# Prefetch of the attention phase's first keys, queries and mask from the tail of the HGRN phase, with an SBUF layout to match

A Trainium2 kernel in raw Bass, reviewed for correctness before it was run.

## The reference

~~~python
import jax, jax.numpy as jnp
from jax import lax
import numpy as np
D_MODEL = 1024
BATCH = 1
SEQ = 2048
DEPTH = 1
CHUNK = 64
QBLOCK = 128
EPS = 1e-6
D_MIX_A = D_MODEL
HGRN_EXPAND = 128
HGRN_HEADS = D_MIX_A // HGRN_EXPAND
HGRN_DK = HGRN_EXPAND
HGRN_DV = D_MIX_A // HGRN_HEADS
D_MIX_B = D_MODEL
SB_HEAD_DIM = 64
SB_HEADS = D_MIX_B // SB_HEAD_DIM
D_MIX = D_MIX_A + D_MIX_B
IN_WIDTHS = (HGRN_HEADS * HGRN_DK, HGRN_HEADS * HGRN_DK, D_MIX_A, D_MIX_A,
             D_MIX_B, D_MIX_B, D_MIX_B, D_MIX_B)
D_IN = sum(IN_WIDTHS)
IN_OFFSETS = tuple(int(v) for v in np.cumsum(IN_WIDTHS)[:-1])
kernel_name = "hybrid_hgrn2_stickbreaking_adaln_trunk"
def rms_norm(x, g):
    xf = x.astype(jnp.float32)
    y = xf * lax.rsqrt(jnp.mean(xf * xf, axis=-1, keepdims=True) + EPS)
    return (y * g.astype(jnp.float32)).astype(x.dtype)
def hgrn2_mixer(q, f_logit, i, lb):
    bsz, seq = q.shape[0], q.shape[1]
    n_chunks = seq // CHUNK
    q = jax.nn.silu(q.astype(jnp.float32))
    fl = f_logit.astype(jnp.float32)
    lb = lb.astype(jnp.float32)
    log_f = jnp.logaddexp(jnp.log(lb), jnp.log1p(-lb) + jax.nn.log_sigmoid(fl))
    k = (1.0 - lb) * jax.nn.sigmoid(-fl)
    def to_chunks(t, d):
        return t.reshape(bsz, n_chunks, CHUNK, HGRN_HEADS, d).transpose(1, 0, 3, 2, 4)
    qc = to_chunks(q, HGRN_DK)
    kc = to_chunks(k, HGRN_DK)
    ic = to_chunks(i.astype(jnp.float32), HGRN_DV)
    bc = jnp.cumsum(to_chunks(log_f, HGRN_DK), axis=3)
    causal = jnp.tril(jnp.ones((CHUNK, CHUNK), dtype=bool))[:, :, None]
    def step(state, xs):
        q_, k_, i_, b_ = xs
        diff = b_[:, :, :, None, :] - b_[:, :, None, :, :]
        decay = jnp.where(causal, jnp.exp(jnp.where(causal, diff, 0.0)), 0.0)
        scores = jnp.einsum('bhtd,bhsd,bhtsd->bhts', q_, k_, decay)
        b_last = b_[:, :, -1, :]
        o = (jnp.einsum('bhts,bhsv->bhtv', scores, i_)
             + jnp.einsum('bhtd,bhdv->bhtv', q_ * jnp.exp(b_), state))
        k_dec = k_ * jnp.exp(b_last[:, :, None, :] - b_)
        state = jnp.exp(b_last)[..., None] * state + jnp.einsum('bhsd,bhsv->bhdv', k_dec, i_)
        return state, o
    s0 = jnp.zeros((bsz, HGRN_HEADS, HGRN_DK, HGRN_DV), jnp.float32)
    _, o = lax.scan(step, s0, (qc, kc, ic, bc))
    return o.transpose(1, 0, 3, 2, 4).reshape(bsz, seq, HGRN_HEADS, HGRN_DV)
def stick_breaking_attention(q, k, v):
    seq = q.shape[1]
    scale = SB_HEAD_DIM ** -0.5
    qh = q.astype(jnp.float32).transpose(0, 2, 1, 3)
    kh = k.astype(jnp.float32).transpose(0, 2, 1, 3)
    vh = v.astype(jnp.float32).transpose(0, 2, 1, 3)
    outs = []
    for nb in range(seq // QBLOCK):
        t0, t1 = nb * QBLOCK, (nb + 1) * QBLOCK
        z = jnp.einsum('bhtd,bhsd->bhts', qh[:, :, t0:t1], kh[:, :, :t1]) * scale
        mask = jnp.arange(t1)[None, :] < (t0 + jnp.arange(QBLOCK))[:, None]
        log_keep = jnp.where(mask, jax.nn.log_sigmoid(-z), 0.0)
        rc = lax.cumsum(log_keep, axis=3, reverse=True)
        after = jnp.concatenate([rc[..., 1:], jnp.zeros_like(rc[..., :1])], axis=-1)
        w = jnp.where(mask, jnp.exp(jax.nn.log_sigmoid(z) + after), 0.0)
        outs.append(jnp.einsum('bhts,bhsd->bhtd', w, vh[:, :, :t1]))
    o = jnp.concatenate(outs, axis=2)
    return o.transpose(0, 2, 1, 3)
def setup_inputs(seed: int = 0) -> dict:
    key = jax.random.key(seed)
    ks = jax.random.split(key, 12)
    f32 = jnp.float32
    x = jax.random.normal(ks[0], (BATCH, SEQ, D_MODEL), f32)
    c = jax.random.normal(ks[1], (BATCH, D_MODEL), f32)
    w_ada = jax.random.normal(ks[2], (DEPTH, D_MODEL, 3 * D_MODEL), f32) * (0.5 * D_MODEL ** -0.5)
    b_ada = jax.random.normal(ks[3], (DEPTH, 3 * D_MODEL), f32) * 0.01
    norm_g = 1.0 + 0.01 * jax.random.normal(ks[4], (DEPTH, D_MODEL), f32)
    w_in = jax.random.normal(ks[5], (DEPTH, D_MODEL, D_IN), f32) * D_MODEL ** -0.5
    lb_logits = jax.random.normal(ks[6], (DEPTH, HGRN_HEADS * HGRN_DK), f32)
    hgrn_norm_g = 1.0 + 0.01 * jax.random.normal(ks[7], (DEPTH, HGRN_DV), f32)
    sb_norm_g = 1.0 + 0.01 * jax.random.normal(ks[8], (DEPTH, SB_HEAD_DIM), f32)
    w_out = jax.random.normal(ks[9], (DEPTH, D_MIX, D_MODEL), f32) * D_MIX ** -0.5
    final_g = 1.0 + 0.01 * jax.random.normal(ks[10], (D_MODEL,), f32)
    return {"x": x, "c": c, "w_ada": w_ada, "b_ada": b_ada, "norm_g": norm_g,
            "w_in": w_in, "lb_logits": lb_logits, "hgrn_norm_g": hgrn_norm_g,
            "sb_norm_g": sb_norm_g, "w_out": w_out, "final_g": final_g}
def reference(x, c, w_ada, b_ada, norm_g, w_in, lb_logits, hgrn_norm_g, sb_norm_g, w_out, final_g):
    bsz, seq = x.shape[0], x.shape[1]
    lb_cum = jnp.cumsum(jax.nn.softmax(lb_logits.astype(jnp.float32), axis=0), axis=0)
    lower_bounds = lb_cum - lb_cum[0:1]
    c_act = jax.nn.silu(c)
    for layer in range(DEPTH):
        mod = c_act @ w_ada[layer] + b_ada[layer]
        shift, scale, gate = jnp.split(mod, 3, axis=-1)
        h = rms_norm(x, norm_g[layer]) * (1.0 + scale[:, None, :]) + shift[:, None, :]
        u = h @ w_in[layer]
        a_q, a_f, a_i, a_g, b_q, b_k, b_v, b_g = jnp.split(u, IN_OFFSETS, axis=-1)
        o_a = hgrn2_mixer(a_q, a_f, a_i, lower_bounds[layer])
        o_a = rms_norm(o_a, hgrn_norm_g[layer]).reshape(bsz, seq, D_MIX_A)
        o_a = (o_a * jax.nn.silu(a_g.astype(jnp.float32))).astype(x.dtype)
        o_b = stick_breaking_attention(b_q.reshape(bsz, seq, SB_HEADS, SB_HEAD_DIM),
                                       b_k.reshape(bsz, seq, SB_HEADS, SB_HEAD_DIM),
                                       b_v.reshape(bsz, seq, SB_HEADS, SB_HEAD_DIM))
        o_b = rms_norm(o_b, sb_norm_g[layer]).reshape(bsz, seq, D_MIX_B)
        o_b = (o_b * jax.nn.silu(b_g.astype(jnp.float32))).astype(x.dtype)
        y = jnp.concatenate([o_a, o_b], axis=-1) @ w_out[layer]
        x = x + gate[:, None, :] * y
    return rms_norm(x, final_g)
_drawn_inputs = setup_inputs
def setup_inputs(seed=0):
    import zlib
    import numpy as np
    out = dict(_drawn_inputs(seed))
    spreads = {}
    factors = {'b_ada': 7.178, 'norm_g': 8.0, 'hgrn_norm_g': 8.0, 'sb_norm_g': 8.0, 'final_g': 5.845}
    for name, (base, spread) in spreads.items():
        noise = np.random.default_rng([zlib.crc32(name.encode()), seed]).standard_normal(out[name].shape)
        drawn = base * np.exp(spread * noise) if base else spread * noise
        out[name] = __import__('jax').numpy.asarray(drawn.astype(out[name].dtype))
    for name, factor in factors.items():
        out[name] = (out[name] * factor).astype(out[name].dtype)
    return out
~~~

## The kernel before

This version passed the check below.

Parts that the change does not touch are left out, as marked.

~~~python
from contextlib import ExitStack
import concourse.bass as bass
from concourse import mybir
F32 = mybir.dt.float32
F32R = mybir.dt.float32r
I32 = mybir.dt.int32
BF16 = mybir.dt.bfloat16
ALU = mybir.AluOpType
ACT = mybir.ActivationFunctionType
AX = mybir.AxisListType
P = 128
D = 1024
SEQ = 2048
KD = D // P
TB = SEQ // P
TG = SEQ // 512
EPS = 1e-6
GH = 8
GD = 128
SH = 16
SD = 64
NHEAD = GH + SH
WC = 256
NCH = 8 * D // WC
CH_T = D // WC
KO = 2 * D // P
KH = KD // 2
NP7 = 7
HALF = SEQ // 2
NLEV = 8
NPRED = 6
class Mem:
    def __init__(self, nc, stack):
        self.nc, self.stack = nc, stack
    def sb(self, name, shape, dt=F32):
        return self.stack.enter_context(self.nc.sbuf_tensor(name, shape, dt))
    def ps(self, name, shape):
        return self.stack.enter_context(self.nc.psum_tensor(name, shape, F32))
    def sem(self, name):
        return self.stack.enter_context(self.nc.semaphore(name))
def condition(nc, io, keep, pt, sv_rows, h_scr):
    with ExitStack() as stack:
        m = Mem(nc, stack)
        AC = 256
# ... lines 45 to 265 left out
H_READY = {1: 4, 5: 8, 2: 12, 4: 16}
# ... lines 267 to 322 left out
W_PIECES = [(0, 1), (1, 5), (5, 7)]
W_ROUND = {0: 1, 2: 2, 1: 3}
# ... lines 325 to 345 left out
PROJ = [("gq", True, 0), ("gf", True, 1), ("sq", True, 4), ("sk", True, 5),
        ("gi", False, 2), ("gg", False, 3), ("sv", False, 6), ("sg", False, 7)]
def project(nc, io, keep, pt, scr, h_scr):
    with ExitStack() as stack:
# ... lines 350 to 369 left out
        NT = 2 * NCH
        PIECE_OF = [0, 1, 1, 1, 1, 2, 2]
        SUMS = {0: 3, 1: 4, 3: 5}
        QUAD = {0: (1, 1), 1: (1, 0), 2: (0, 0), 3: (0, 1)}
# ... lines 374 to 419 left out
        with nc.Block() as block:
# ... lines 421 to 536 left out
            def _(dve):
# ... lines 538 to 558 left out
                def summed(n, k):
# ... lines 560 to 569 left out
                    if k == 1:
                        wait_free(dve, n, 0)
                    nc.vector.tensor_tensor(dst, bank[:, :], add, ALU.add).then_inc(sum_ready, 1)
                for n in range(NT):
                    p, opening = n // NCH, n % NCH == 0
# ... lines 575 to 607 left out
            def _(sp):
                def load_w(n):
                    sp.wait_ge(w_split, 3 * n)
                    sp.dma_start(w_raw[:, :, :], io["w_in"][n % NCH]).then_inc(w_in_sem, 16)
                def load_h(i):
                    j, g, kb = ((1, 0, 0), (2, 1, 0), (3, 1, 1), (4, 1, 1), (5, 0, 1))[i]
# ... lines 614 to 617 left out
                    dst = x[:, j].rearrange("p (k n) -> p k n", k=KH)
                    sp.dma_start(dst, h_scr[g, kb * KH:(kb + 1) * KH].rearrange("k p n -> p k n")).then_inc(pt["h_in"][j], 16)
                def store(n, q):
                    name, rows, _ = kind(n)
# ... lines 622 to 624 left out
                    if rows:
# ... lines 626 to 628 left out
                        if name == "gq":
                            sp.dma_start(dst[0][f0:f0 + P, t0:t0 + 512], src).then_inc(u_stored[q][n % 2], 16)
                        else:
                            first, second = (src, sg[:, q % 2, :]) if name == "gf" else (sg[:, q % 2, :], src)
                            sems = (u_stored[q][n % 2], sg_stored[q % 2])
                            sp.dma_start(dst[0][f0:f0 + P, t0:t0 + 512], first).then_inc(sems[0 if name == "gf" else 1], 16)
                            sp.dma_start(dst[1][f0:f0 + P, t0:t0 + 512], second).then_inc(sems[1 if name == "gf" else 0], 16)
                    else:
                        t = t_at[n, q]
                        sp.wait_ge(t_taken, t)
                        dst = scr[name][0][t0 // P:t0 // P + 4, :, f0:f0 + P].rearrange("b p n -> p b n")
                        sp.dma_start(dst, stt[:, (t - 1) % 2, :].rearrange("p (b n) -> p b n", b=4)).then_inc(stt_stored[(t - 1) % 2], 16)
                load_w(1)
                for n in range(NT):
# ... lines 643 to 649 left out
                        if back is not None:
                            store(back, i)
                    if last:
                        load_h(4)
                    if feature(n):
                        for q in range(4):
                            store(n, q)
                for q in range(4):
                    store(NT - 1, q)
                for q in range(4):
                    for e in range(2):
                        sp.wait_ge(u_stored[q][e], 16 * max(v for (n, r), v in u_st.items() if r == q and n % 2 == e))
                for e in range(2):
                    sp.wait_ge(sg_stored[e], 16 * max(v for (n, q), v in sg_st.items() if q % 2 == e))
                    sp.wait_ge(stt_stored[e], 16 * (len(t_at) // 2))
def hgrn(nc, io, keep, scr, o_scr):
    with ExitStack() as stack:
        m = Mem(nc, stack)
        HB = P // 2
        q = m.sb("hq", [P, 4, SEQ])
        k = m.sb("hk", [P, 2, SEQ])
        f = m.sb("hf", [P, 2, SEQ])
        val = m.sb("hi", [P, 2, TB, GD])
        gat = m.sb("hg", [P, 2, TB, GD])
        sc = m.sb("hsc", [P, 2, SEQ])
        kt = m.sb("hkt", [P, 2, TB, GD])
        state = m.sb("hst", [P, 2, TB, GD])
        tot = m.sb("htot", [P, 2, SEQ])
        og = m.sb("hog", [P, 2, TB, GD])
        sqr = m.sb("hsqr", [P, 2, 512])
        near = m.sb("hnear", [P, 2, TB, HB])
        mask = m.sb("hmask", [P, NPRED, HB], I32)
        ps = [[m.ps(f"hps{e}{b}", [P, 512]) for b in range(4)] for e in range(2)]
        mask_in = m.sem("mask_in")
        q_in = [m.sem(f"q_in{s}") for s in range(4)]
        k_in = [m.sem(f"k_in{e}") for e in range(2)]
        f_in = [m.sem(f"f_in{e}") for e in range(2)]
# ... lines 687 to 702 left out
        STEPS = 11
        KL = 2 * (NLEV - 1)
        T_, DS_, O_ = 8, 9, 10
        BANKS = [2 if s < NLEV - 1 else 4 for s in range(STEPS)]
        HOME = [2 * (s % 2) if s < NLEV - 1 else 0 for s in range(STEPS)]
        MM0 = [sum(BANKS[:s]) for s in range(STEPS + 1)]
        MB = MM0[STEPS]
        TURN = [[sum(HOME[x] <= b < HOME[x] + BANKS[x] for x in range(s)) for b in range(4)] for s in range(STEPS + 1)]
# ... lines 711 to 726 left out
        with nc.Block() as block:
            @block.sync
            def _(sp):
                sp.sem_inc(og_stored[0], 16)
                sp.sem_inc(og_stored[1], 16)
                def load_qkf(i, u, first):
                    for e in range(2):
                        rows = bass.ds(i * (4 * P) + (2 * u + e) * P, P)
                        if u >= 2:
                            sp.wait_ge(mm_ready[e], count(i, u - 2, MB, MB))
                        if first:
                            sp.dma_start(k[:, e, :], scr["gf"][1][rows, :]).then_inc(k_in[e], 16)
                        sp.dma_start(q[:, 2 * (u % 2) + e, :], scr["gq"][0][rows, :]).then_inc(q_in[2 * (u % 2) + e], 16)
                        if e == 0 and not first:
                            sp.wait_ge(q_level, count(i, u - 1, 2 * NLEV, 4))
                            sp.wait_ge(k_level, count(i, u - 1, KL, 2))
                        sp.dma_start(f[:, e, :], scr["gf"][0][rows, :]).then_inc(f_in[e], 16)
                    for e in range(2):
                        if not first:
                            rows = bass.ds(i * (4 * P) + (2 * u + e) * P, P)
                            sp.wait_ge(mm_ready[e], count(i, u - 1, MB, MM0[T_ + 1]))
                            sp.dma_start(k[:, e, :], scr["gf"][1][rows, :]).then_inc(k_in[e], 16)
                def load_vg(i, u, e, first):
                    cols = bass.ds(i * (4 * GD) + (2 * u + e) * GD, GD)
                    if not first:
                        sp.wait_ge(mm_ready[e], count(i, u - 1, MB, MB))
                    sp.dma_start(val[:, e], scr["gi"][0][:, :, cols].rearrange("b p n -> p b n")).then_inc(val_in[e], 16)
                    if not first:
                        sp.wait_ge(og_ready, count(i, u - 1, 8, 4 * (e + 1)))
                    sp.dma_start(gat[:, e], scr["gg"][0][:, :, cols].rearrange("b p n -> p b n")).then_inc(gat_in[e], 16)
                def store(i, u, e):
                    sp.wait_ge(og_ready, count(i, u, 8, 4 * (e + 1)))
                    cols = bass.ds(i * (4 * GD) + (2 * u + e) * GD, GD)
                    sp.dma_start(o_scr[:, :, cols].rearrange("b p n -> p b n"), og[:, e]).then_inc(og_stored[e], 16)
                def turn(i, u):
                    load_qkf(i, u, False)
                    for e in range(2):
                        load_vg(i, u, e, False)
                        store(i, u - 1, e)
                load_qkf(0, 0, True)
                sp.dma_start(mask[:, :, :], io["mask"]).then_inc(mask_in, 16)
                load_vg(0, 0, 0, True)
                load_vg(0, 0, 1, True)
                with nc.sync.Fori(0, n_two - 1) as i:
                    turn(i, 1)
                    turn(i, 2)
                turn(n_two - 1, 1)
                for e in range(2):
                    store(n_two - 1, 1, e)
                    sp.wait_ge(og_stored[e], 16 * (2 * n_two + 1))
            @block.tensor
            def _(pe):
                ident = keep["ident"]
                with nc.tensor.Fori(0, n_two) as i:
                    for u in range(2):
                        for s in range(STEPS):
                            for e in range(2):
                                if s == 0:
                                    pe.wait_ge(k_in[e], count(i, u, 16, 16))
                                    pe.wait_ge(q_in[2 * u + e], i * 16 + 16)
                                elif s <= NLEV:
                                    pe.wait_ge(q_level, count(i, u, 2 * NLEV, 2 * (s - 1) + e + 1))
                                    if s >= 2:
                                        pe.wait_ge(k_level, count(i, u, KL, 2 * (s - 2) + e + 1))
                                elif s == DS_:
                                    pe.wait_ge(val_in[e], count(i, u, 16, 16))
                                elif s == O_:
                                    pe.wait_ge(placed[e], count(i, u, 2, 4))
                                for b in range(HOME[s], HOME[s] + BANKS[s]):
                                    pe.wait_ge(bank_free[e][b], count(i, u, TURN[STEPS][b], TURN[s][b] + 1))
                                    if s < NLEV - 1:
                                        for r in range(8):
                                            c = 8 * (b - HOME[s]) + r
                                            for h in range(2):
                                                half = slice(c * P + h * HB, c * P + (h + 1) * HB)
                                                mm = nc.tensor.matmul(ps[e][b][h * HB:(h + 1) * HB, r * HB:(r + 1) * HB], k[:, e, half],
                                                                      q[:, 2 * u + e, half], start=True, stop=True)
                                        mm.then_inc(mm_ready[e], 1)
                                        continue
                                    for r in range(4):
# ... lines 807 to 819 left out
                                        else:
                                            mm = nc.tensor.matmul(out, sc[:, e, toks], val[:, e, c, :], start=True, stop=(c == 0))
                                            if c > 0:
                                                mm = nc.tensor.matmul(out, q[:, 2 * u + e, toks], state[:, e, c, :], start=False, stop=True)
                                    mm.then_inc(mm_ready[e], 1)
            @block.scalar
            def _(act):
                with nc.scalar.Fori(0, n_two) as i:
                    for u in range(2):
                        for s in (6, 7, T_, O_):
                            for e in range(2):
                                for b in range(HOME[s], HOME[s] + BANKS[s]):
                                    act.wait_ge(mm_ready[e], count(i, u, MB, MM0[s] + b - HOME[s] + 1))
                                    if s == 6:
                                        src = ps[e][b][:, :].rearrange("p (c n) -> p c n", c=8)
# ... lines 835 to 856 left out
            def _(pool):
                TL = 2 * (NLEV - 1)
# ... lines 859 to 866 left out
                def levels(i, u, first):
                    for s in range(1, NLEV):
                        for e in range(2):
# ... lines 870 to 872 left out
                            if j > 0:
                                pool.wait_ge(k_level, count(i, u, KL, 2 * (s - 2) + e + 1))
                                pool.wait_ge(tot_ready, count(i, u, TL, 2 * (j - 1) + e + 1))
                            pool.wait_ge(mm_ready[e], count(i, u, MB, MM0[s + 1]))
                            kk = level_views(k, e, j, 0)
                            nc.gpsimd.tensor_tensor(kk, kk, pair_tot(e, j, 1), ALU.mult).then_inc(k_level, 1)
                def totals(i, u):
                    pool.wait_ge(q_level, count(i, u - 1, 2 * NLEV, 2 * NLEV))
                    pool.wait_ge(k_level, count(i, u - 1, KL, KL))
                    if u >= 2:
                        pool.wait_ge(st_step, count(i, u - 2, 2 * (TB - 1), 2 * (TB - 1)))
# ... lines 884 to 895 left out
            def _(dve):
# ... lines 897 to 908 left out
                with nc.vector.Fori(0, n_two) as i:
                    for u in range(2):
                        for s in range(NLEV):
                            for e in range(2):
                                if s < NPRED:
                                    for b in range(HOME[s], HOME[s] + BANKS[s]):
                                        dve.wait_ge(mm_ready[e], count(i, u, MB, MM0[s] + b - HOME[s] + 1))
                                        if s == 0 and b == HOME[s]:
                                            dve.wait_ge(placed[e], count(i, u, 2, 2))
# ... lines 918 to 921 left out
                                else:
                                    dve.wait_ge(mm_ready[e], count(i, u, MB, MM0[s + 1]))
                                if s == 0:
                                    dve.wait_ge(f_in[e], count(i, u, 16, 16))
                                    nc.vector.tensor_tensor(q[:, 2 * u + e, :], q[:, 2 * u + e, :], f[:, e, :], ALU.mult).then_inc(q_level, 1)
                                else:
                                    j = s - 1
                                    dve.wait_ge(q_level, count(i, u, 2 * NLEV, 2 * (s - 1) + e + 1))
                                    if j > 0:
                                        dve.wait_ge(tot_ready, count(i, u, 2 * (NLEV - 1), 2 * (j - 1) + e + 1))
                                    qq = level_views(q, 2 * u + e, j, 1)
                                    nc.vector.tensor_tensor(qq, qq, pair_tot(e, j, 0), ALU.mult).then_inc(q_level, 1)
                        for e in range(2):
                            decay = decay_at(u, e)
                            dve.wait_ge(tot_ready, count(i, u, 2 * (NLEV - 1), 2 * (NLEV - 2) + e + 1))
                            for c in range(TB - 1):
                                b, r = c // 4, c % 4
                                if r == 0:
                                    dve.wait_ge(mm_ready[e], count(i, u, MB, MM0[DS_] + b + 1))
                                if c > 0:
                                    dve.wait_ge(st_step, count(i, u, 2 * (TB - 1), e * (TB - 1) + c))
                                nc.vector.scalar_tensor_tensor(state[:, e, c + 1, :], state[:, e, c, :], decay[:, c:c + 1],
                                                               ps[e][b][:, r * P:(r + 1) * P], ALU.mult, ALU.add).then_inc(st_step, 1)
                                if r == 3 or c == TB - 2:
                                    dve.wait_ge(st_step, count(i, u, 2 * (TB - 1), e * (TB - 1) + c + 1))
                                    nc.vector.sem_inc(bank_free[e][b], 1)
                        for e in range(2):
                            dve.wait_ge(gat_in[e], count(i, u, 16, 16))
                            dve.wait_ge(og_stored[e], count(i, u, 16, 16))
                            for b in range(4):
                                dve.wait_ge(sq_ready, count(i, u, 8, 4 * e + b + 1))
                                nc.vector.tensor_reduce(keep["stats"][:, bass.ds(i * (4 * TB) + ((2 * u + e) * TB + 4 * b), 4)],
                                                        sqr[:, b % 2, :].rearrange("p (c n) -> p c n", c=4), AX.X,
                                                        ALU.add).then_inc(red_ready, 1)
                                nc.vector.tensor_tensor(og[:, e, 4 * b:4 * b + 4, :], ps[e][b][:, :].rearrange("p (c n) -> p c n", c=4),
                                                        gat[:, e, 4 * b:4 * b + 4, :], ALU.mult).then_inc(og_ready, 1)
                                dve.wait_ge(og_ready, count(i, u, 8, 4 * e + b + 1))
                                nc.vector.sem_inc(bank_free[e][b], 1)
def stick(nc, io, keep, scr, o_scr):
    pieces = []
    for qb in range(TB):
        end = (qb + 1) * P
        cut = 0 if end <= D else (512 if end <= D + 512 else D)
        pieces.append((qb, cut, end - cut))
        if cut:
            pieces.append((qb, 0, cut))
    NP = len(pieces)
    PP = 2 * NP
    parts = [[(lo + a, min(512, width - a)) for a in range(0, width, 512)] for _, lo, width in pieces]
    before = [sum(len(x) for x in parts[:n]) for n in range(NP)]
    NS = sum(len(x) for x in parts)
    group_end = [max(n for n in range(NP) if pieces[n][0] // 4 == g) for g in range(4)]
    half_end = max(n for n in range(NP) if pieces[n][0] < TB // 2)
    SCALE = float(SD) ** -0.5
    NH2 = SH // 2
    with ExitStack() as stack:
        m = Mem(nc, stack)
        q = m.sb("aq", [P, 2, 2, SEQ], F32R)
        k = m.sb("ak", [P, 2, 2, SEQ], F32R)
        val = m.sb("av", [P, TB, 2 * SD])
        prev = m.sb("ap", [P, TB, 2 * SD])
        delta = m.sb("ad", [P, 2, TB, 2 * SD])
        gat = m.sb("ag", [P, 2, TB, 2 * SD])
        keepf = m.sb("akeep", [P, 2, 2, D])
        run = m.sb("run", [P, 2, 2, SEQ])
        wt = m.sb("wt", [P, 8, 512])
        ot = m.sb("aot", [P, 512])
        og = m.sb("aog", [P, TB, 2 * SD])
        sqr = m.sb("asqr", [P, 512])
        unit_b = m.sb("unit_b", [P, P], BF16)
        never_b = m.sb("never_b", [P, P], BF16)
        never = m.sb("never", [P, P])
        z_ps = [m.ps(f"z_ps{e}", [P, D]) for e in range(2)]
        t_ps = [m.ps(f"t_ps{a}", [P, 512]) for a in range(2)]
        o_ps = m.ps("o_ps", [P, 512])
        r_ps = m.ps("r_ps", [P, 512])
        q_in = [m.sem(f"aq_in{h}") for h in range(2)]
        k_in = [m.sem(f"ak_in{b}") for b in range(2)]
        val_in = m.sem("aval_in")
        gat_in = [m.sem(f"agat_in{b}") for b in range(2)]
        never_in = m.sem("never_in")
        ones_set = m.sem("ones_set")
        delta_ready = m.sem("delta_ready")
        z_ready = m.sem("z_ready")
        keep_ready = m.sem("keep_ready")
        run_ready = m.sem("run_ready")
        t_ready = m.sem("t_ready")
        wt_ready = m.sem("wt_ready")
        av_ready = m.sem("av_ready")
        ot_ready = m.sem("aot_ready")
        r_ready = m.sem("ar_ready")
        sq_ready = m.sem("asq_ready")
        red_ready = m.sem("ared_ready")
        og_ready = m.sem("aog_ready")
        og_stored = m.sem("aog_stored")
        n_it = NH2 // 2
        LAG_T, LAG_AV, LAG_OT, LAG_R, LAG_SQ, LAG_OG = 2, 3, 4, 5, 6, 7
# ... lines 1019 to 1023 left out
        def last_part(n, e):
            return part_list(n, e)[-1][0]
        def home(qb):
            return qb // 2 % 2 * D if qb < TB // 2 else 0
        def group(n):
# ... lines 1029 to 1036 left out
                step(n_it - 1, n, True)
        def there(n, last):
            return 0 <= n and not (last and n >= PP)
        with nc.Block() as block:
            @block.sync
            def _(sp):
                def rows_of(i, b, e):
                    return bass.ds(i * (4 * SD) + (2 * b + e) * SD, SD)
                def cols_of(i, b):
                    return bass.ds(i * (4 * SD) + b * (2 * SD), 2 * SD)
                def load_q(i, b, h):
                    toks = slice(h * D, (h + 1) * D)
                    for e in range(2):
                        for part in range(2):
                            for dup in range(2):
                                dst = q[dup * SD:(dup + 1) * SD, e, part, toks].bitcast(F32)
                                sp.dma_start(dst, scr["sq"][part][rows_of(i, b, e), toks]).then_inc(q_in[h], 16)
                def load_k(i, b):
                    for e in range(2):
                        for part in range(2):
                            dst = k[part * SD:(part + 1) * SD, b, e, :].bitcast(F32)
                            sp.dma_start(dst, scr["sk"][part][rows_of(i, b, e), :]).then_inc(k_in[b], 16)
                def load_v(i, b):
                    cols = cols_of(i, b)
                    now = scr["sv_rows"][1:SEQ + 1, cols].rearrange("(b p) n -> p b n", p=P)
                    old = scr["sv_rows"][0:SEQ, cols].rearrange("(b p) n -> p b n", p=P)
                    sp.dma_start(val[:, :, :], now).then_inc(val_in, 16)
                    sp.dma_start(prev[:, :, :], old).then_inc(val_in, 16)
                def load_g(i, b):
                    sp.dma_start(gat[:, b], scr["sg"][0][:, :, cols_of(i, b)].rearrange("b p n -> p b n")).then_inc(gat_in[b], 16)
                def store(i, b):
                    sp.wait_ge(og_ready, i * 8 + (4 * (b + 1) + 1))
                    cols = bass.ds(i * (4 * SD) + (D + b * 2 * SD), 2 * SD)
                    sp.dma_start(o_scr[:, :, cols].rearrange("b p n -> p b n"), og[:, :, :]).then_inc(og_stored, 16)
                def turn(i, b, more, more2):
                    nb, ni = (1, i) if b == 0 else (0, i + 1)
                    if more:
                        sp.wait_ge(delta_ready, i * 2 + (b + 1))
                        load_v(ni, nb)
                        sp.wait_ge(z_ready, i * (2 * PP) + 2 * (b * NP + half_end + 1))
                        load_q(ni, nb, 0)
                        sp.wait_ge(z_ready, i * (2 * PP) + 2 * NP * (b + 1))
                        load_q(ni, nb, 1)
                    if more2:
                        load_k(i + 1, b)
                    store(i, b)
                    if more2:
                        load_g(i + 1, b)
                sp.sem_inc(og_stored, 16)
                sp.dma_start(never[:, :], io["never"]).then_inc(never_in, 16)
                load_k(0, 0)
                load_q(0, 0, 0)
                load_v(0, 0)
                load_q(0, 0, 1)
                load_k(0, 1)
                load_g(0, 0)
                load_g(0, 1)
                with nc.sync.Fori(0, n_it - 1) as j:
                    turn(j, 0, True, True)
                    turn(j, 1, True, True)
                turn(n_it - 1, 0, True, False)
                turn(n_it - 1, 1, False, False)
                sp.wait_ge(og_stored, 16 * NH2 + 16)
            @block.gpsimd
            def _(pool):
                def difference(i, b, first):
                    pool.wait_ge(val_in, i * 64 + 32 * (b + 1))
# ... lines 1104 to 1111 left out
            @block.tensor
            def _(pe):
                nc.tensor.sem_inc(r_ready, 1)
                pe.wait_ge(ones_set, 2)
                def scores(i, n, e):
                    b, qb, lo, width = at(n)
                    if e == 0 and n % NP == 0:
                        pe.wait_ge(k_in[b], i * 64 + 64 * (n // PP + 1))
                        pe.wait_ge(q_in[0], i * 256 + 128 * (n // NP + 1))
                    if e == 0 and n % NP == half_end + 1:
                        pe.wait_ge(q_in[1], i * 256 + 128 * (n // NP + 1))
                    pe.wait_ge(keep_ready, i * (2 * PP) + (2 * n + e + 1))
                    for a in range(0, width, 512):
                        wd = min(512, width - a)
                        diag = lo + a + wd == (qb + 1) * P
                        q_hi = q[:, e, 0, qb * P:(qb + 1) * P]
                        q_lo = q[:, e, 1, qb * P:(qb + 1) * P]
                        kk = k[:, b, e, lo + a:lo + a + wd]
                        zz = z_ps[e][:, a:a + wd]
                        nc.tensor.matmul(zz, q_hi, kk, start=True, stop=False)
                        if diag:
                            nc.tensor.matmul(z_ps[e][:, a + wd - P:a + wd], unit_b[:, :], never_b[:, :],
                                             start=False, stop=False, skip_group_check=True)
                        mm = nc.tensor.matmul(zz, q_lo, kk, start=False, stop=True)
                    mm.then_inc(z_ready, 1)
                def transposes(i, n, e):
                    qb = at(n)[1]
                    pe.wait_ge(run_ready, i * (2 * PP) + (2 * n + e + 1))
                    src = run[:, e, qb % 2, home(qb):]
                    for a, key, wd in part_list(n, e):
                        if a >= 2:
                            pe.wait_ge(wt_ready, i * (4 * NS) + (a - 1))
# ... lines 1144 to 1147 left out
                def weighted(i, n):
# ... lines 1149 to 1151 left out
                    if diag and qb % 4 == 0:
                        pe.wait_ge(ot_ready, i * 8 + (4 * (n // NP) + qb // 4 + 1))
                    if n % NP == 0:
                        pe.wait_ge(delta_ready, i * 2 + (n // NP + 1))
# ... lines 1156 to 1221 left out
            def _(dve):
                nc.vector.sem_inc(red_ready, 1)
                nc.vector.sem_inc(og_ready, 1)
                dve.wait_ge(never_in, 16)
                nc.vector.tensor_copy(never_b[:, :], never[:, :]).then_inc(ones_set, 1)
                nc.vector.tensor_copy(unit_b[:, :], keep["ident"][:, :]).then_inc(ones_set, 1)
                dve.wait_ge(ones_set, 2)
                def step(i, n, last):
# ... lines 1230 to 1246 left out
                    if there(n2, last) and group(n2) is not None:
# ... lines 1248 to 1250 left out
                        stats = keep["stats"][:, :].rearrange("p (h t) -> p t h", t=TB)[:, lo:lo + 4, bass.ds(i * 4 + (GH + 2 * (n2 // NP)), 2)]
                        nc.vector.tensor_reduce(stats, sqr[:, :].rearrange("p (b e n) -> p b e n", b=4, n=SD), AX.X, ALU.add).then_inc(red_ready, 1)
                        if g % 4 == 0:
                            dve.wait_ge(gat_in[b], i * 16 + 16 * (nxt + 1))
# ... lines 1255 to 1258 left out
def output(nc, io, keep, o_scr, out):
    with ExitStack() as stack:
# ... lines 1261 to 1294 left out
        YS = 8
        n_loop = TB // 2 - 2
        with nc.Block() as block:
            @block.sync
            def _(sp):
                def load_o(i, t):
                    if t >= 2:
                        sp.wait_ge(t_ready, i * 8 + 4 * (t - 1))
                    sp.dma_start(o[:, t % 2, :], o_scr[bass.ds(i * 2 + t, 1)].rearrange("a p n -> p (a n)")).then_inc(o_in[t % 2], 16)
                def load_x(i, t):
                    if t >= 2:
                        sp.wait_ge(out_stored[t % 2], i * 16 + 16 * (t // 2))
                    sp.dma_start(x[:, t % 2, :], io["x_blocks"][bass.ds(i * 2 + t, 1)].rearrange("a p n -> p (a n)")).then_inc(x_in[t % 2], 16)
                def load_w(k):
                    if k >= 4:
                        sp.wait_ge(w_split, k - 3)
                    sp.dma_start(w_raw[:, k % 4, :], io["w_out"][:, k, :]).then_inc(w_loaded[k], 16)
                def store(i, t):
                    sp.wait_ge(out_ready, i * 2 + (t + 1))
# ... lines 1314 to 1316 left out
                for k in range(KO):
                    load_w(k)
                sp.dma_start(g_out[:, :], io["final_g"].partition_broadcast(P)).then_inc(g_in, 16)
                load_o(0, 2)
                load_o(0, 3)
# ... lines 1322 to 1410 left out
            def _(dve):
# ... lines 1412 to 1416 left out
                nc.vector.tensor_scalar(rv[:, 0, 0:n_g], stats[:, 0:n_g], 1.0 / GD, EPS, ALU.mult, ALU.add).then_inc(r_step, 1)
                nc.vector.tensor_scalar(rv[:, 0, n_g:n_all], stats[:, n_g:n_all], 1.0 / SD, EPS, ALU.mult, ALU.add).then_inc(root_in, 1)
                dve.wait_ge(r_step, 1)
                dve.wait_ge(root_ready, 1)
# ... lines 1421 to 1487 left out
def build(nc, io, out):
    scr = {
        "gq": [nc.dram_tensor("s_gq", (D, SEQ), F32).ap()],
        "gf": [nc.dram_tensor(f"s_g{n}", (D, SEQ), F32).ap() for n in "fk"],
        "sq": [nc.dram_tensor(f"s_q{n}", (D, SEQ), F32).ap() for n in ("hi", "lo")],
        "sk": [nc.dram_tensor(f"s_k{n}", (D, SEQ), F32).ap() for n in ("hi", "lo")],
    }
    for name in ("gi", "gg", "sg"):
        scr[name] = [nc.dram_tensor(f"s_{name}", (TB, P, D), F32).ap()]
    scr["sv_rows"] = nc.dram_tensor("s_sv", (SEQ + 1, D), F32).ap()
    scr["sv"] = [scr["sv_rows"][1:SEQ + 1, :].rearrange("(b p) n -> b p n", p=P)]
    h_scr = nc.dram_tensor("s_h", (2, KD, P, 512), F32).ap()
    o_scr = nc.dram_tensor("s_o", (TB, P, 2 * D), F32).ap()
    with ExitStack() as stack:
        m = Mem(nc, stack)
        keep = {
            "ident": m.sb("ident", [P, P]),
            "gate": m.sb("gate", [P, D]),
            "lb": m.sb("lb", [P, 2, GH]),
            "g_hgrn": m.sb("g_hgrn", [P, 1]),
            "g_stick": m.sb("g_stick", [P, 1]),
            "stats": m.sb("stats", [P, NHEAD * TB]),
        }
        with ExitStack() as hstack:
            hm = Mem(nc, hstack)
            at = [nc.sbuf_base]
            hc_hi = hm.sb("hc_hi", [P, NP7, KH * 512], F32R)
            at.append(nc.sbuf_base)
            hc_lo = hm.sb("hc_lo", [P, NP7, KH * 512], F32R)
            at.append(nc.sbuf_base)
            w = hm.sb("w", [P, 2, 2, NP7, KH * P], F32R)
            second = at[2] + 2 * NP7 * KH * P * 4
            pt = {
                "hc_hi": hc_hi, "hc_lo": hc_lo, "w_hi": w[:, :, 0], "w_lo": w[:, :, 1],
                "w_raw": hm.sb("w_raw", [P, 4, KH * P]),
                "w_sum": nc.alloc_sbuf_tensor_at("w_sum", [P, 2, 2, NP7, KH * P], F32, offset=at[2])[:, :, 1],
                "h_raw": nc.alloc_sbuf_tensor_at("h_raw", [P, NP7, KH * 512], F32, offset=at[1]),
                "xg": nc.alloc_sbuf_tensor_at("xg", [P, 3, 4, D], F32, offset=at[0] + KH * 512 * 4),
                "xg3": nc.alloc_sbuf_tensor_at("xg3", [P, 4, D], F32, offset=second),
                "ada": nc.alloc_sbuf_tensor_at("ada0", [P, KD, WC], F32, offset=second + 4 * D * 4),
                "h_out": [hm.sem(f"h_out{i}") for i in range(2)],
                "h_in": {j: hm.sem(f"h_in{j}") for j in range(1, 6)},
            }
            for name in ("w_loaded", "t_done", "w_high", "w_split", "hi_ready", "h_high", "h_sum", "h_split", "u_ready"):
                pt[name] = hm.sem(name)
            condition(nc, io, keep, pt, scr["sv_rows"], h_scr)
            project(nc, io, keep, pt, scr, h_scr)
        hgrn(nc, io, keep, scr, o_scr)
        stick(nc, io, keep, scr, o_scr)
        output(nc, io, keep, o_scr, out)
def level_masks(np):
    s, t = np.arange(P)[:, None] % (P // 2), np.arange(P // 2)[None, :]
    masks = [s == t]
    for j in range(NPRED - 1):
        b = 1 << j
        masks.append((t // b == s // b + 1) & (s // b % 2 == 0))
    return np.stack(masks, 1).astype(np.int32)
def never_mask(np):
    return np.where(np.arange(P)[None, :] < np.arange(P)[:, None], 0.0, -1e30).astype(np.float32)
def kernel(x, c, w_ada, b_ada, norm_g, w_in, lb_logits, hgrn_norm_g, sb_norm_g, w_out, final_g):
    import numpy as np
    import concourse.bacc as bacc
    from concourse.bass_utils import run_bass_kernel_spmd
    def col(v):
# ... lines 1552 to 1573 left out
    for name, a in arrays.items():
        a = np.ascontiguousarray(a)
        ins[f"in_{name}"] = a
        io[name] = nc.dram_tensor(f"in_{name}", a.shape, mybir.dt.from_np(a.dtype), kind="ExternalInput").ap()
    io["x_blocks"] = io["x"].rearrange("(b p) n -> b p n", p=P)
    out = nc.dram_tensor("out", (TB, P, D), F32, kind="ExternalOutput").ap()
# ... lines 1580 to 1583 left out
~~~

## The change

The stick-breaking attention phase used to open by waiting for its first key, query and mask loads. This version issues those loads from the sync engine near the end of the HGRN phase, into SBUF bytes that HGRN no longer needs. `hf` is moved next to `hq`, and `aq` is regrouped by sequence half, so that two fixed-offset tensors (`aq_ahead`, `ak_ahead`) cover exactly the first half of `aq` and the first key buffer of `ak`. The semaphores for these loads and the mask tile move to the enclosing scope, so the attention phase simply waits on them.

~~~diff
--- before.py
+++ after.py
@@ -661,15 +661,15 @@
                         sp.wait_ge(u_stored[q][e], 16 * max(v for (n, r), v in u_st.items() if r == q and n % 2 == e))
                 for e in range(2):
                     sp.wait_ge(sg_stored[e], 16 * max(v for (n, q), v in sg_st.items() if q % 2 == e))
                     sp.wait_ge(stt_stored[e], 16 * (len(t_at) // 2))
-def hgrn(nc, io, keep, scr, o_scr):
+def hgrn(nc, io, keep, ahead, scr, o_scr):
     with ExitStack() as stack:
         m = Mem(nc, stack)
         HB = P // 2
         q = m.sb("hq", [P, 4, SEQ])
+        f = m.sb("hf", [P, 2, SEQ])
         k = m.sb("hk", [P, 2, SEQ])
-        f = m.sb("hf", [P, 2, SEQ])
         val = m.sb("hi", [P, 2, TB, GD])
         gat = m.sb("hg", [P, 2, TB, GD])
         sc = m.sb("hsc", [P, 2, SEQ])
         kt = m.sb("hkt", [P, 2, TB, GD])
@@ -770,8 +770,22 @@
                 with nc.sync.Fori(0, n_two - 1) as i:
                     turn(i, 1)
                     turn(i, 2)
                 turn(n_two - 1, 1)
+                sp.dma_start(keep["never"][:, :], io["never"]).then_inc(ahead["never_in"], 16)
+                for e in range(2):
+                    sp.wait_ge(q_level, count(n_two - 1, 1, 2 * NLEV, 4))
+                    sp.wait_ge(k_level, count(n_two - 1, 1, KL, 2))
+                    for part in range(2):
+                        sp.dma_start(ahead["k"][part * SD:(part + 1) * SD, e, :],
+                                     scr["sk"][part][e * SD:(e + 1) * SD, :]).then_inc(ahead["k_in"][0], 16)
+                for e in range(2):
+                    sp.wait_ge(mm_ready[0], count(n_two - 1, 0, MB, MB))
+                    sp.wait_ge(mm_ready[1], count(n_two - 1, 0, MB, MB))
+                    for part in range(2):
+                        for dup in range(2):
+                            sp.dma_start(ahead["q"][dup * SD:(dup + 1) * SD, e, part, :],
+                                         scr["sq"][part][e * SD:(e + 1) * SD, 0:D]).then_inc(ahead["q_in"][0], 16)
                 for e in range(2):
                     store(n_two - 1, 1, e)
                     sp.wait_ge(og_stored[e], 16 * (2 * n_two + 1))
             @block.tensor
@@ -956,9 +970,9 @@
                                 nc.vector.tensor_tensor(og[:, e, 4 * b:4 * b + 4, :], ps[e][b][:, :].rearrange("p (c n) -> p c n", c=4),
                                                         gat[:, e, 4 * b:4 * b + 4, :], ALU.mult).then_inc(og_ready, 1)
                                 dve.wait_ge(og_ready, count(i, u, 8, 4 * e + b + 1))
                                 nc.vector.sem_inc(bank_free[e][b], 1)
-def stick(nc, io, keep, scr, o_scr):
+def stick(nc, io, keep, ahead, scr, o_scr):
     pieces = []
     for qb in range(TB):
         end = (qb + 1) * P
         cut = 0 if end <= D else (512 if end <= D + 512 else D)
@@ -975,9 +989,9 @@
     SCALE = float(SD) ** -0.5
     NH2 = SH // 2
     with ExitStack() as stack:
         m = Mem(nc, stack)
-        q = m.sb("aq", [P, 2, 2, SEQ], F32R)
+        q = m.sb("aq", [P, 2, 2, 2, D], F32R)
         k = m.sb("ak", [P, 2, 2, SEQ], F32R)
         val = m.sb("av", [P, TB, 2 * SD])
         prev = m.sb("ap", [P, TB, 2 * SD])
         delta = m.sb("ad", [P, 2, TB, 2 * SD])
@@ -989,18 +1003,16 @@
         og = m.sb("aog", [P, TB, 2 * SD])
         sqr = m.sb("asqr", [P, 512])
         unit_b = m.sb("unit_b", [P, P], BF16)
         never_b = m.sb("never_b", [P, P], BF16)
-        never = m.sb("never", [P, P])
+        never = keep["never"]
         z_ps = [m.ps(f"z_ps{e}", [P, D]) for e in range(2)]
         t_ps = [m.ps(f"t_ps{a}", [P, 512]) for a in range(2)]
         o_ps = m.ps("o_ps", [P, 512])
         r_ps = m.ps("r_ps", [P, 512])
-        q_in = [m.sem(f"aq_in{h}") for h in range(2)]
-        k_in = [m.sem(f"ak_in{b}") for b in range(2)]
+        q_in, k_in, never_in = ahead["q_in"], ahead["k_in"], ahead["never_in"]
         val_in = m.sem("aval_in")
         gat_in = [m.sem(f"agat_in{b}") for b in range(2)]
-        never_in = m.sem("never_in")
         ones_set = m.sem("ones_set")
         delta_ready = m.sem("delta_ready")
         z_ready = m.sem("z_ready")
         keep_ready = m.sem("keep_ready")
@@ -1048,9 +1060,9 @@
                     toks = slice(h * D, (h + 1) * D)
                     for e in range(2):
                         for part in range(2):
                             for dup in range(2):
-                                dst = q[dup * SD:(dup + 1) * SD, e, part, toks].bitcast(F32)
+                                dst = q[dup * SD:(dup + 1) * SD, h, e, part, :].bitcast(F32)
                                 sp.dma_start(dst, scr["sq"][part][rows_of(i, b, e), toks]).then_inc(q_in[h], 16)
                 def load_k(i, b):
                     for e in range(2):
                         for part in range(2):
@@ -1082,11 +1094,8 @@
                     store(i, b)
                     if more2:
                         load_g(i + 1, b)
                 sp.sem_inc(og_stored, 16)
-                sp.dma_start(never[:, :], io["never"]).then_inc(never_in, 16)
-                load_k(0, 0)
-                load_q(0, 0, 0)
                 load_v(0, 0)
                 load_q(0, 0, 1)
                 load_k(0, 1)
                 load_g(0, 0)
@@ -1123,10 +1132,10 @@
                     pe.wait_ge(keep_ready, i * (2 * PP) + (2 * n + e + 1))
                     for a in range(0, width, 512):
                         wd = min(512, width - a)
                         diag = lo + a + wd == (qb + 1) * P
-                        q_hi = q[:, e, 0, qb * P:(qb + 1) * P]
-                        q_lo = q[:, e, 1, qb * P:(qb + 1) * P]
+                        q_hi = q[:, qb // 8, e, 0, qb % 8 * P:(qb % 8 + 1) * P]
+                        q_lo = q[:, qb // 8, e, 1, qb % 8 * P:(qb % 8 + 1) * P]
                         kk = k[:, b, e, lo + a:lo + a + wd]
                         zz = z_ps[e][:, a:a + wd]
                         nc.tensor.matmul(zz, q_hi, kk, start=True, stop=False)
                         if diag:
@@ -1506,8 +1515,9 @@
             "lb": m.sb("lb", [P, 2, GH]),
             "g_hgrn": m.sb("g_hgrn", [P, 1]),
             "g_stick": m.sb("g_stick", [P, 1]),
             "stats": m.sb("stats", [P, NHEAD * TB]),
+            "never": m.sb("never", [P, P]),
         }
         with ExitStack() as hstack:
             hm = Mem(nc, hstack)
             at = [nc.sbuf_base]
@@ -1531,10 +1541,18 @@
             for name in ("w_loaded", "t_done", "w_high", "w_split", "hi_ready", "h_high", "h_sum", "h_split", "u_ready"):
                 pt[name] = hm.sem(name)
             condition(nc, io, keep, pt, scr["sv_rows"], h_scr)
             project(nc, io, keep, pt, scr, h_scr)
-        hgrn(nc, io, keep, scr, o_scr)
-        stick(nc, io, keep, scr, o_scr)
+        base = nc.sbuf_base
+        ahead = {
+            "q": nc.alloc_sbuf_tensor_at("aq_ahead", [P, 2, 2, D], F32, offset=base),
+            "k": nc.alloc_sbuf_tensor_at("ak_ahead", [P, 2, SEQ], F32, offset=base + 4 * SEQ * 4),
+            "q_in": [m.sem(f"aq_in{h}") for h in range(2)],
+            "k_in": [m.sem(f"ak_in{b}") for b in range(2)],
+            "never_in": m.sem("never_in"),
+        }
+        hgrn(nc, io, keep, ahead, scr, o_scr)
+        stick(nc, io, keep, ahead, scr, o_scr)
         output(nc, io, keep, o_scr, out)
 def level_masks(np):
     s, t = np.arange(P)[:, None] % (P // 2), np.arange(P // 2)[None, :]
     masks = [s == t]
~~~

## The check

The check is the build for the chip, then a run in the instruction-level simulator with its race detector on. The run must end, and the outputs must be finite and agree with the reference within bounds. The ways it can end:

A. it passes
B. a data race: two accesses to the same memory (SBUF, PSUM or DRAM) that nothing orders, a PSUM bank conflict among them
C. a semaphore race: a wait that different increments can meet, or an increment or clear that is not ordered with a wait and can change what the wait sees
D. deadlock or hang: instructions wait on each other for ever, whether the build finds the cycle, the simulator stops, or the run times out
E. NaN or inf turns up in an output or on the way
F. wrong values: finite, but they differ from the reference by more than the check allows
G. a read of memory that was never written or still holds another tile's data, or an access out of bounds
H. the build refuses the kernel: no space, an operand or instruction that the hardware rules do not allow, or a check of the builder such as low-precision accumulation
I. the chip stops the program with an error

## The review, before the run

**Address overlap.** `hq` is 4·2048·4 = 32 KiB at `base`, and the moved `hf` follows at `base`+32 KiB. In `stick`, `aq` `[P, 2, 2, 2, D]` is also 32 KiB at `base`, and `ak` starts at `base`+32 KiB.
- `aq_ahead` `[P, 2, 2, D]` covers 16 KiB. That is `aq[:, 0]`, and also `hq` slots 0 and 1.
- `ak_ahead` at `base + 4 * SEQ * 4` covers 16 KiB. That is `ak[:, 0]`, and exactly `hf`.
- `never` is the last tensor in `keep` and is 512 bytes, so alignment padding should not separate `nc.sbuf_base` from the next tensor.

**Writes over `hf`.** The last user is unit (n_two-1, 1).
- DVE reads `f` at s=0, giving `q_level` 1 and 2. Level 1 (j=0) gives `q_level` 3 and 4, and Pool's level 1 gives `k_level` 1 and 2.
- The prefetch waits for `count(n_two - 1, 1, 2 * NLEV, 4)` and `count(n_two - 1, 1, KL, 2)`. These are the conditions under which `load_qkf` already overwrites `f`.
- Pool's `totals` presumably reads `f` as well. It should precede `levels` of the same unit on Pool, and the old reload rested on the same order.
- The late `decay` read is gated on the last `tot_ready`, so it appears to come from `tot`, not `f`.

**Writes over `hq` slots 0 and 1.** These slots belong to u=0; unit (n_two-1, 1) uses slots 2 and 3.
- The last reads are PE's O_ matmuls of unit (n_two-1, 0). Both `mm_ready` waits at `count(n_two - 1, 0, MB, MB)` cover them, as the old `u >= 2` reload did.
- DVE's in-place writes reach SP through `q_level`, PE and `mm_ready`.

**Deadlock.** SP reaches the new waits after `turn(n_two - 1, 1)`, which has loaded everything the last unit needs and stored the unit before it.
- DVE's last `og_stored` wait is 64. The initial 16 plus three stores gives 64.
- The final store does not gate the levels SP now waits for. There is no cycle.

**Counts in `stick`.**
- `k_in[0]`: 2·2 DMAs give 64, and PE waits for 64.
- `q_in[0]`: 2·2·2 DMAs give 128, and PE waits for 128.
- `never_in`: 16 against 16.
- The three matching opening loads are removed from `stick`, so nothing is counted twice. Later loads continue from the same totals.

**In flight across the phase boundary.** SP does not wait for the prefetches before HGRN ends.
- Their semaphores live in the outer `m`, so HGRN's exit does not release them.
- No visible early write in `stick` touches these bytes. `load_q(0, 0, 1)` goes to `aq[:, 1]` and `load_k(0, 1)` to `ak[:, 1]`.
- `load_q(…, 0)` over `aq[:, 0]` waits for `z_ready`, which follows PE's wait on `q_in[0]`.

**DRAM sources.** At the end of `project`, SP waits for the final counts of `u_stored` and `sg_stored`. Both halves of `sq` and `sk` have therefore landed.

**Indices and dtypes.**
- `qb // 8` and `qb % 8` match D = 1024 with 128-row blocks.
- Source rows `e*SD` equal `rows_of(0, 0, e)`, and columns `0:D` equal half 0.
- The prefetch writes F32 bytes that PE reads as F32R, as the old `.bitcast(F32)` destinations did. No arithmetic changes.

**Space.** HGRN needs about 189.5 KiB plus about 7 KiB of `keep`. The Trainium skill's SBUF page gives about 208 KiB usable. `stick` is unchanged in total. `condition`, `project` and `output` each carry 512 more bytes, and not all of their allocations are visible.

**Least trusted.** The first doubt is `alloc_sbuf_tensor_at` at an offset above the current `sbuf_base`. Its earlier uses lay inside space already allocated. If it moved the base, HGRN would run out of room, but nothing in the code suggests that it does. The second doubt is those 512 bytes in the tight phases.

Chances: A 86%, B 4%, C 2%, D 1%, E 1%, F 1%, G 1%, H 4%, I 0%.

Forecast: A.

## The result

The version read memory that it had not written, or went out of bounds.

~~~text
RuntimeError: Attempt to read data for sbuf tensor aq (id: 55) accessed memory that's potentially conflicting with
  - aq_ahead_13131 (line 1547, 
~~~

## The repair

A later version passed the same check. Against the failing version:

~~~diff
--- before.py
+++ after.py
@@ -770,26 +770,26 @@
                 with nc.sync.Fori(0, n_two - 1) as i:
                     turn(i, 1)
                     turn(i, 2)
                 turn(n_two - 1, 1)
                 sp.dma_start(keep["never"][:, :], io["never"]).then_inc(ahead["never_in"], 16)
                 for e in range(2):
                     sp.wait_ge(q_level, count(n_two - 1, 1, 2 * NLEV, 4))
                     sp.wait_ge(k_level, count(n_two - 1, 1, KL, 2))
                     for part in range(2):
-                        sp.dma_start(ahead["k"][part * SD:(part + 1) * SD, e, :],
+                        sp.dma_start(ahead["k"][part * SD:(part + 1) * SD, 0, e, :].bitcast(F32),
                                      scr["sk"][part][e * SD:(e + 1) * SD, :]).then_inc(ahead["k_in"][0], 16)
                 for e in range(2):
                     sp.wait_ge(mm_ready[0], count(n_two - 1, 0, MB, MB))
                     sp.wait_ge(mm_ready[1], count(n_two - 1, 0, MB, MB))
                     for part in range(2):
                         for dup in range(2):
-                            sp.dma_start(ahead["q"][dup * SD:(dup + 1) * SD, e, part, :],
+                            sp.dma_start(ahead["q"][dup * SD:(dup + 1) * SD, 0, e, part, :].bitcast(F32),
                                          scr["sq"][part][e * SD:(e + 1) * SD, 0:D]).then_inc(ahead["q_in"][0], 16)
                 for e in range(2):
                     store(n_two - 1, 1, e)
                     sp.wait_ge(og_stored[e], 16 * (2 * n_two + 1))
             @block.tensor
             def _(pe):
                 ident = keep["ident"]
                 with nc.tensor.Fori(0, n_two) as i:
                     for u in range(2):
@@ -984,20 +984,20 @@
     parts = [[(lo + a, min(512, width - a)) for a in range(0, width, 512)] for _, lo, width in pieces]
     before = [sum(len(x) for x in parts[:n]) for n in range(NP)]
     NS = sum(len(x) for x in parts)
     group_end = [max(n for n in range(NP) if pieces[n][0] // 4 == g) for g in range(4)]
     half_end = max(n for n in range(NP) if pieces[n][0] < TB // 2)
     SCALE = float(SD) ** -0.5
     NH2 = SH // 2
     with ExitStack() as stack:
         m = Mem(nc, stack)
-        q = m.sb("aq", [P, 2, 2, 2, D], F32R)
-        k = m.sb("ak", [P, 2, 2, SEQ], F32R)
+        q, k = ahead["q"], ahead["k"]
+        m.sb("qk_home", [P, 8 * SEQ])
         val = m.sb("av", [P, TB, 2 * SD])
         prev = m.sb("ap", [P, TB, 2 * SD])
         delta = m.sb("ad", [P, 2, TB, 2 * SD])
         gat = m.sb("ag", [P, 2, TB, 2 * SD])
         keepf = m.sb("akeep", [P, 2, 2, D])
         run = m.sb("run", [P, 2, 2, SEQ])
         wt = m.sb("wt", [P, 8, 512])
         ot = m.sb("aot", [P, 512])
         og = m.sb("aog", [P, TB, 2 * SD])
@@ -1538,20 +1538,20 @@
                 "h_out": [hm.sem(f"h_out{i}") for i in range(2)],
                 "h_in": {j: hm.sem(f"h_in{j}") for j in range(1, 6)},
             }
             for name in ("w_loaded", "t_done", "w_high", "w_split", "hi_ready", "h_high", "h_sum", "h_split", "u_ready"):
                 pt[name] = hm.sem(name)
             condition(nc, io, keep, pt, scr["sv_rows"], h_scr)
             project(nc, io, keep, pt, scr, h_scr)
         base = nc.sbuf_base
         ahead = {
-            "q": nc.alloc_sbuf_tensor_at("aq_ahead", [P, 2, 2, D], F32, offset=base),
-            "k": nc.alloc_sbuf_tensor_at("ak_ahead", [P, 2, SEQ], F32, offset=base + 4 * SEQ * 4),
+            "q": nc.alloc_sbuf_tensor_at("aq", [P, 2, 2, 2, D], F32R, offset=base),
+            "k": nc.alloc_sbuf_tensor_at("ak", [P, 2, 2, SEQ], F32R, offset=base + 4 * SEQ * 4),
             "q_in": [m.sem(f"aq_in{h}") for h in range(2)],
             "k_in": [m.sem(f"ak_in{b}") for b in range(2)],
             "never_in": m.sem("never_in"),
         }
         hgrn(nc, io, keep, ahead, scr, o_scr)
         stick(nc, io, keep, ahead, scr, o_scr)
         output(nc, io, keep, o_scr, out)
 def level_masks(np):
     s, t = np.arange(P)[:, None] % (P // 2), np.arange(P // 2)[None, :]
~~~

## Which parts matter

Each of these was run through the same check:

- only the part of the repair at lines 779 to 779 (from `sp.dma_start(ahead["k"][part * SD:(part + 1) * SD, e, :],`) of the failing version: was refused by the build ("IndexError: too many indices for AP: access pattern is 3-dimensional, but 4 were indexed /   line 1598, in kernel: build(nc, io, out) /   line 1553, in build: hgrn(nc, io, keep, ahead, scr, o_scr)")
- only the part of the repair at lines 786 to 786 (from `sp.dma_start(ahead["q"][dup * SD:(dup + 1) * SD, e, part, :],`) of the failing version: was refused by the build ("IndexError: too many indices for AP: access pattern is 4-dimensional, but 5 were indexed /   line 1598, in kernel: build(nc, io, out) /   line 1553, in build: hgrn(nc, io, keep, ahead, scr, o_scr)")
- only the part of the repair at lines 993 to 994 (from `q = m.sb("aq", [P, 2, 2, 2, D], F32R)`) of the failing version: was refused by the build ("IndexError: too many indices for AP: access pattern is 4-dimensional, but 5 were indexed /   line 1554, in build: stick(nc, io, keep, ahead, scr, o_scr) /   line 1053, in stick: @block.sync")
- only the part of the repair at lines 1547 to 1548 (from `"q": nc.alloc_sbuf_tensor_at("aq_ahead", [P, 2, 2, D], F32, offset=bas`) of the failing version: was refused by the build ("AssertionError: in_.size() = 131072, out.size() = 262144 in_.shape = (64, 2048), out.shape = (64, 2, 2048) /   line 1598, in kernel: build(nc, io, out) /   line 1553, in build: hgrn(nc, io, keep, ahead, scr, o_scr)")
- the repair without its part at lines 779 to 779 (from `sp.dma_start(ahead["k"][part * SD:(part + 1) * SD, e, :],`) of the failing version: was refused by the build ("AssertionError: in_.size() = 131072, out.size() = 262144 in_.shape = (64, 2048), out.shape = (64, 2, 2048) /   line 1598, in kernel: build(nc, io, out) /   line 1553, in build: hgrn(nc, io, keep, ahead, scr, o_scr)")
- the repair without its part at lines 786 to 786 (from `sp.dma_start(ahead["q"][dup * SD:(dup + 1) * SD, e, part, :],`) of the failing version: was refused by the build ("AssertionError: in_.size() = 65536, out.size() = 131072 in_.shape = (64, 1024), out.shape = (64, 2, 1024) /   line 1598, in kernel: build(nc, io, out) /   line 1553, in build: hgrn(nc, io, keep, ahead, scr, o_scr)")

## Why

**The fault.** The first half of the queries and the first key buffer are written under one tensor name and read under another. The `build` function creates two extra tensors at fixed offsets:

`"q": nc.alloc_sbuf_tensor_at("aq_ahead", [P, 2, 2, D], F32, offset=base),`

`"k": nc.alloc_sbuf_tensor_at("ak_ahead", [P, 2, SEQ], F32, offset=base + 4 * SEQ * 4),`

`stick` then allocates its own pair over the same bytes: `q = m.sb("aq", [P, 2, 2, 2, D], F32R)` and `k = m.sb("ak", [P, 2, 2, SEQ], F32R)`.

**Order of events.** At the end of `hgrn`, SP writes `ahead["q"]`, which is 2·2·1024·4 = 16 KiB per partition. The eight transfers cover both partition halves and every `e` and `part`, so by the arithmetic all of `aq[:, 0]` receives data.

The change deletes `load_q(0, 0, 0)` and `load_k(0, 0)` from `stick`. Nothing visible therefore writes those bytes as `aq` or `ak` before their first use. PE passes its waits on `k_in` and `q_in`, and `scores` issues `nc.tensor.matmul(zz, q_hi, kk, start=True, stop=False)`. There `q_hi` is a slice of `aq`, and for the first query block it lies in half 0.

The simulator sees a read for `aq` of bytes that belong to `aq_ahead`: "Attempt to read data for sbuf tensor aq (id: 55) accessed memory that's potentially conflicting with", followed by `aq_ahead_13131`, placed at line 1547. The message concerns which tensor owns the bytes. As far as it is printed, it reports neither a missing wait nor a wrong value.

**The repair.** `aq` and `ak` become single full-size tensors, allocated in `build` at the same offsets. The prefetch writes into them with an added index 0 and `.bitcast(F32)`, and `stick` takes them by `q, k = ahead["q"], ahead["k"]`. Writer and reader now share one tensor.

`m.sb("qk_home", [P, 8 * SEQ])` reserves 8·2048·4 = 64 KiB, the joint size of `aq` and `ak`. It keeps `av` and later tensors off those bytes. By the code it is needed because `stick` no longer allocates the pair itself; the repair without it was not run.

**Cure or silence.** By the arithmetic, the transfers, addresses, waits and counts are the same before and after. The repair puts right the ownership that the checker tracks. It does not change the data the matmul would receive.

**What the runs of parts show.** Each tested part alone was refused by the build for an index or size mismatch. So was the repair without its key transfer line or its query transfer line. The pieces depend on one another through the tensor shapes, so these runs do not isolate a smaller cure.

**What had no part in it.** The passing version keeps the move of `hf`, the regrouping of `aq` by half, `qb // 8` and `qb % 8`, all the waits before the prefetch, the outer semaphores and `keep["never"]`.

**Not settled.** The message is cut after its first entry, so other conflicting tensors may have been listed. The failing instruction is not named; `q_hi` and `q_lo` are the visible reads of `aq`. `ak` has the same pattern, but no run shows the key half failing on its own.

## On a chip

Probably no harm: by the code's arithmetic the prefetch puts the right bytes at the addresses PE reads, and PE waits for both semaphores first. The Trainium skill's page on SBUF describes an operand as a start address with steps and counts, with no tensor identity, so the objection looks like the checker's alone. No run on a chip is shown.

## The review in hindsight

The review forecast a pass and gave G 1%. Its section on address overlap worked out correctly that `aq_ahead` "covers 16 KiB. That is `aq[:, 0]`", and took equal addresses as enough for the handover. That omission shows beside a sentence that is right about the dtype: "The prefetch writes F32 bytes that PE reads as F32R, as the old `.bitcast(F32)` destinations did." The old destination was a view of `q` itself; the new one is a different tensor. The review checked the dtype side of that comparison and left the owner unchecked.

Listing writer and reader by tensor would have shown the risk before any run. With `load_q(0, 0, 0)` and `load_k(0, 0)` removed, no visible line writes half 0 of `aq` or `ak[:, 0]` under those names before `scores` reads them. The same diff handles the mask differently, with one shared tensor: `never = keep["never"]`.

The review did place its least trust in `alloc_sbuf_tensor_at`, but for moving the base and running out of room. Its checks of counts, waits and indices are consistent with the repaired version, which keeps those lines and passes.

## What to carry to other kernels

When a change hands data from one phase to the next through a fixed-offset allocation, list the writer and reader of each byte by tensor as well as by address. This simulator refused a read through one SBUF tensor of bytes written through another, even though the addresses match by arithmetic and the waits did not have to change. Allocate one tensor in the scope that encloses both phases, use views of it on both sides, and reserve its bytes in the phase that allocates around it. The waits that free those bytes before the prefetch, and the reader's wait on the prefetch, are still needed.
